# A change to a kernel

A Trainium2 kernel in Tile. Each change is traced through the code before it is run; then its result is given, and at the end why.

## The inputs

From the reference program:

~~~python
D_MODEL = 1024
BATCH = 1
SEQ = 128
DEPTH = 2
DEC_BATCH = 1
DEC_SEQ = 512
PAST_LEN = 128
GRID_W = 64
EPS = 1e-6
GATE_FLOOR = 1e-30
GDN_HEADS = 4
GDN_DK = 64
GDN_DV = 64
GDN_CONV = 5
GDN_CHUNK = 64
GDN_QK = GDN_HEADS * GDN_DK
GDN_W = GDN_HEADS * GDN_DV
GDN_CONV_CH = 2 * GDN_QK + GDN_W
HG_HEADS = 4
HG_DK = 64
HG_DV = 64
HG_CHUNK = 64
HG_QK = HG_HEADS * HG_DK
HG_W = HG_HEADS * HG_DV
MLA_HEADS = 4
MLA_Q_RANK = 384
MLA_KV_RANK = 256
MLA_NOPE = 128
MLA_ROPE = 64
MLA_DV = 128
MLA_QK = MLA_NOPE + MLA_ROPE
MLA_W = MLA_HEADS * MLA_DV
ROPE_BASE = 10000.0
Q_BLOCK = 128
MIX_W = GDN_W + HG_W + MLA_W
IN_SIZES = (GDN_QK, GDN_QK, GDN_W, GDN_W, 2 * GDN_HEADS, 2 * GDN_HEADS,
            HG_QK, HG_W, 2 * HG_QK, HG_W,
            MLA_Q_RANK, MLA_KV_RANK, MLA_ROPE)
IN_DIM = sum(IN_SIZES)
D_FF = -(-8 * D_MODEL // (3 * 256)) * 256
kernel_name = 'hybrid_gdn_hgrn2_mla_diffusion_step'
F32 = jnp.float32
~~~

The reference program's inputs, by name, type and shape:

~~~text
x_prompt: float32 [1, 128, 1024]
x_sample: float32 [1, 512, 1024]
cache_mla_ckv: float32 [1, 2, 128, 256]
cache_mla_krope: float32 [1, 2, 128, 64]
state_gdn: float32 [1, 2, 2, 4, 64, 64]
state_hgrn: float32 [1, 2, 2, 4, 64, 64]
c: float32 [1, 1024]
c_ctx: float32 [1024]
w_ada: float32 [2, 1024, 6144]
b_ada: float32 [2, 6144]
g_pre_mix: float32 [2, 1024]
g_post_mix: float32 [2, 1024]
g_pre_ffn: float32 [2, 1024]
g_post_ffn: float32 [2, 1024]
w_in: float32 [2, 1024, 3024]
w_out: float32 [2, 1024, 1024]
gdn_conv_w: float32 [2, 768, 5]
gdn_a_log: float32 [2, 2, 4]
gdn_dt_bias: float32 [2, 2, 4]
gdn_norm_w: float32 [2, 64]
hgrn_lb: float32 [2, 256]
hgrn_norm_w: float32 [2, 64]
mla_q_norm_w: float32 [2, 384]
mla_w_uq: float32 [2, 384, 768]
mla_kv_norm_w: float32 [2, 256]
mla_w_ukv: float32 [2, 256, 1024]
w_ffn_in: float32 [2, 1024, 5632]
w_ffn_out: float32 [2, 2816, 1024]
~~~

## The kernel

This version passes the check below. Parts that the changes do not touch are left out, as marked.

~~~python
import math
from contextlib import ExitStack
import numpy as np
import concourse.bass as bass
import concourse.tile as tile
from concourse import mybir
F32 = mybir.dt.float32
F32R = mybir.dt.float32r
U32 = mybir.dt.uint32
AF = mybir.ActivationFunctionType
ALU = mybir.AluOpType
AX = mybir.AxisListType
L = 2
D = 1024
KD = 8
TS, TP, TC = 512, 128, 128
NT = TS + TP
HALF = NT // 2
NC = NT // 64
NCS = TS // 64
NFF = 22
EPS = 1e-6
FLOOR = 1e-30
HALVES = ((0, HALF), (HALF, NT), (HALF, TS), (TS, NT))
SEGS = (((0, HALF, 0),), ((HALF, TS, 0), (TS, NT, 1)), ((HALF, TS, 0),), ((TS, NT, 1),))
BASE = (0, HALF, HALF, HALF)
WHOLE = tuple(enumerate(HALVES[:2]))
def local(piece):
    a, b = HALVES[piece]
    return slice(a - BASE[piece], b - BASE[piece])
QSCALE = 192 ** -0.5
HP = (slice(0, 64), slice(64, 128))
BUFS = {"h": 8, "r": 12, "w0": 7, "w1": 7}
NRAW = 7
NSPLIT = 3
WK = 4
SCRATCH = 4096
EPRI = 40000
WPRI = 20000
ORDER = "g0 g1 i0|2*e0 i1+L0|2*m0+e1 P0|f0 a0|m1+f1"
ALAG, BLAG = 3, 1
NSP, NFILL, NPACE = 6, 8, 8
AD0, AD1 = 7, 3
UTAGS = ("w1", "w1", "w1", "h", "h", "r", "r", "r")
SPRI = 5000
NKEEP = 6
GR = (1, 2), (1, 2)
MPRI = 8000
HPRI = 0
KPRI = 0
CPRI = 8000
T_Q, T_K, T_V, T_Z = 0, 1, 2, 3
W_AB = 8
FIRST = ((W_AB, ("g0", "g1")), (T_V, ("g0", "g1")))
W_HG = 9
W_CQ = 19
W_CKV = 22
N_WIN = 24
V_GPM, V_GOM, V_GPF, V_GOF, V_BADA = 0, 8, 16, 24, 32
V_CONV, V_GNW, V_HNW, V_QNW, V_KNW = 80, 110, 111, 112, 115
V_ALOG, V_DT = 117, 121
NVEC = 125
C_ID, C_OBD, C_L, C_U, C_GM, C_LU = 0, 128, 256, 512, 640, 1024
C_SEL, C_PERM, C_DUP = 1152, 1168, 1296
NCST = 1552
def shape_constants():
# ... lines 67 to 69 left out
    same = (p[:, None] // 64) == (p[None, :] // 64)
# ... lines 71 to 79 left out
    for n, b in enumerate((2, 4, 8, 16, 32)):
        blk = (r // (2 * b)) == (q // (2 * b))
        lo = blk & ((r // b) % 2 == 1) & ((q // b) % 2 == 0)
        up = blk & ((r // b) % 2 == 0) & ((q // b) % 2 == 1)
        c[:, C_GM + (n + 1) * 64:C_GM + (n + 2) * 64] = lo | up
        if b == 16:
            c[:, C_LU:C_LU + 64] = lo
            c[:, C_LU + 64:C_LU + 128] = up
    for hp in range(2):
# ... lines 89 to 99 left out
def rope_tables():
    rows = TS // 64
    row = np.repeat(np.arange(rows, dtype=np.float32), 64)
    col = np.tile(np.arange(64, dtype=np.float32), rows)
# ... lines 104 to 109 left out
    st = sn[:, f // 32, f % 16].T * np.where((f // 16) % 2 == 0, -1.0, 1.0)[:, None]
# ... lines 111 to 114 left out
def gview(arr, g):
    return arr[:, g, 0:NCS] if g < 2 else arr[:, :, NCS:NC]
def pview(t, g):
    if g < 2:
        return t.rearrange("p (c t) -> p c t", t=64)
    return t[:, 0:256].rearrange("p (d c t) -> p d c t", d=2, t=64)
def flat3(ap):
    return ap.rearrange("p c t -> p (c t)")
def all_mask(m):
    return m.unsqueeze(2).to_broadcast([128, 2, NC, 64])
def all_scal(s):
    return s.unsqueeze(3).to_broadcast([128, 2, NC, 64])
def units(g):
    if g < 2:
        return [(g, c, c * 64) for c in range(NCS)]
    return [(d, NCS + c, (d * 2 + c) * 64) for d in range(2) for c in range(NC - NCS)]
def two(ap, i0, i1):
    st = i1 - i0
    if st > 0:
        return ap[:, i0:i1 + 1:st]
    return ap[:, i0:(i1 - 1 if i1 > 0 else None):st]
class Builder:
    def __init__(self, ctx, tc, I, O, dbg=None):
        self.tc, self.nc, self.I, self.O = tc, tc.nc, I, O
        self.dbg = dbg
        mk = lambda n, **k: ctx.enter_context(tc.tile_pool(name=n, bufs=1, **k))
# ... lines 141 to 150 left out
    def nm(self, s):
        self.uid += 1
        return f"{s}_{self.uid}"
    def blk(self, shape, dt=F32, tag=None):
        tag = tag or self.btag
        return self.rp.tile(list(shape), dt, tag=tag, name=self.nm(tag), bufs=BUFS[tag])
    def use(self, ptag, btag):
        self.ptag, self.btag = ptag, btag
    def small(self, tag, shape, bufs=1, dt=F32):
        return self.sp.tile(shape, dt, tag=tag, name=self.nm(tag), bufs=bufs)
    def ps(self, shape=(128, 512), tag=None):
        tag = tag or self.ptag
        if tag == "g":
            self.alt = 1 - getattr(self, "alt", 0)
            tag = f"g{self.alt}"
        return self.pp.tile(list(shape), F32, tag=tag, name=self.nm("m"), bufs=2)
    def tap(self, name, ap):
        if self.dbg is not None:
            self.dbg(self.nc, name, ap)
    def setup(self):
        nc, I = self.nc, self.I
        nc.scalar.preload_act_table_set("natural_log_exp_and_others")
        ct = self.small("ct", [128, KD, 2])
        nc.sync.dma_start(out=ct, in_=I["cT"])
        self.cst = self.cp.tile([128, NCST], F32, name="cst")
        nc.sync.dma_start(out=self.cst[:, 0:C_OBD], in_=I["cst"][:, 0:C_OBD])
        self.vec = self.cp.tile([128, L, NVEC], F32, name="vec")
        nc.sync.dma_start(out=self.vec, in_=I["vecs"])
        c = self.cst
        self.ident = c[:, C_ID:C_ID + 128]
        self.obd = c[:, C_OBD:C_OBD + 128]
        self.Lm = c[:, C_L:C_L + 256].rearrange("p (d j) -> p d j", d=2)
        self.U = c[:, C_U:C_U + 128].rearrange("p (d j) -> p d j", d=2)
        self.GM = c[:, C_GM:C_GM + 384].rearrange("p (b j) -> p b j", b=6)
        self.lo16, self.up16 = c[:, C_LU:C_LU + 64], c[:, C_LU + 64:C_LU + 128]
        self.sel = c[:, C_SEL:C_SEL + 16].rearrange("p (h j) -> p h j", h=2)
        self.perm = c[:, C_PERM:C_PERM + 128]
        self.dup = c[:, C_DUP:C_DUP + 256].rearrange("p (r j) -> p r j", r=2)
        self.onesD = self.cp.tile([128, 128], F32, name="onesD")
        nc.vector.memset(self.onesD, 1.0 / D)
        self.epst = self.cp.tile([128, 1], F32, name="epst")
        nc.vector.memset(self.epst, EPS)
        self.onet = self.cp.tile([128, 1], F32, name="onet")
        nc.vector.memset(self.onet, 1.0)
        self.drP = [self.dp.tile([8, 2 * NC, 16, 16], F32, name=f"drP{i}") for i in range(2)]
        self.drT = [self.dp.tile([8, 2 * NC, 16, 16], F32, name=f"drT{i}") for i in range(2)]
        self.xd = [self.dp.tile([128, KD, NT], F32, name=f"xd{i}") for i in range(3)]
        self.mods, self.mod = {}, {}
        e = self.small("ce", [128, KD, 2])
        self.ex(e, ct, AF.Exp, scale=-1.0)
        nc.vector.tensor_scalar_add(e, e, 1.0)
        nc.vector.reciprocal(e, e)
        self.sc = self.cp.tile([128, KD, 32], F32, name="silu_c")
        nc.vector.memset(self.sc, 0.0)
        nc.vector.tensor_tensor(out=self.sc[:, :, 0:2], in0=ct, in1=e, op=ALU.mult)
        lb = self.small("lbe", [128, L, 2])
        nc.sync.dma_start(out=lb, in_=I["lb"])
        mxl = self.small("lbm", [128, 2])
        nc.vector.tensor_tensor(out=mxl, in0=lb[:, 0], in1=lb[:, 1], op=ALU.max)
        for l in range(L):
            nc.vector.tensor_tensor(out=lb[:, l], in0=lb[:, l], in1=mxl, op=ALU.subtract)
        self.ex(lb, lb, AF.Exp)
        sm = self.small("lbs", [128, 2])
        nc.vector.tensor_tensor(out=sm, in0=lb[:, 0], in1=lb[:, 1], op=ALU.add)
        nc.vector.reciprocal(sm, sm)
        self.lb = self.cp.tile([128, L, 2], F32, name="lbounds")
        self.lb1 = self.cp.tile([128, L, 2], F32, name="lbounds1")
        g = self.small("lbg", [128, L, 2])
        for l in range(L):
            nc.vector.tensor_tensor(out=g[:, l], in0=lb[:, l], in1=sm, op=ALU.mult)
        nc.vector.tensor_tensor(out=g[:, 1], in0=g[:, 0], in1=g[:, 1], op=ALU.add)
        for l in range(L):
            nc.vector.tensor_tensor(out=self.lb[:, l], in0=g[:, l], in1=g[:, 0], op=ALU.subtract)
        nc.vector.tensor_scalar(out=self.lb1, in0=self.lb, scalar1=-1.0, scalar2=1.0, op0=ALU.mult, op1=ALU.add)
    def ada(self, l, groups, tag, btag, depth):
        nc, I = self.nc, self.I
        ring = [self.blk([128, 2, 512], tag=btag) for _ in range(depth)]
        unit = 0
        if l not in self.mods:
            self.mods[l] = self.small("mods", [128, 48, 2], bufs=2)
        mods = self.mods[l]
        for ng in groups:
            acc = self.ps(tag=tag)
            for k in range(KD):
                for j in range(4):
                    raw = ring[unit // 2 % depth][:, unit % 2]
                    unit += 1
                    nc.sync.dma_start(out=raw, in_=I["w_ada"][l, ng, k, j])
                    nc.tensor.matmul(acc[32 * j:32 * j + 32, :], lhsT=self.sc[:, k, :], rhs=raw,
                                     start=(k == 0), stop=(k == KD - 1), tile_position=(0, 32 * j))
                    if j % 2 or k + 1 < KD:
                        yield
            row = ring[unit // 2 % depth][:, unit % 2]
            unit += 1
            nc.scalar.activation(row, acc, AF.Copy)
            tp = self.ps(tag=tag)
            for b in range(4):
                nc.tensor.transpose(tp[:, b * 128:(b + 1) * 128], row[:, b * 128:(b + 1) * 128], self.ident)
            tpv = tp.rearrange("p (b j r) -> p b j r", b=4, j=4)
            for b in range(4):
                mv = mods[:, ng * 16:(ng + 1) * 16].rearrange("p (j b) s -> p j b s", b=4)[:, :, b]
                bv = self.vec[:, l, V_BADA + ng * 16:V_BADA + (ng + 1) * 16].rearrange("p (j b) -> p j b", b=4)[:, :, b]
                nc.vector.tensor_tensor(out=mv, in0=tpv[:, b, :, 0:2],
                                        in1=bv.unsqueeze(2).to_broadcast([128, 4, 2]), op=ALU.add)
            self.ada_end(l, ng)
    def start(self, xs, tag, btag, depth):
        nc, I = self.nc, self.I
# ... lines 258 to 262 left out
        for f in range(2):
# ... lines 264 to 280 left out
            G = self.small("mg", [128, 4, 2], bufs=2)
# ... lines 282 to 286 left out
        cr = self.cp.tile([128, 384], F32R, name="cstr")
# ... lines 288 to 291 left out
    def ada_end(self, l, ng):
        nc = self.nc
        mods = self.mods[l]
        def gv(off):
            return self.vec[:, l, off:off + 8].unsqueeze(2).to_broadcast([128, 8, 2])
        def gain(nme, sc, off):
            t = self.small(nme, [128, 8, 2], bufs=2)
            nc.vector.tensor_scalar_add(t, sc, 1.0)
            nc.vector.tensor_tensor(out=t, in0=t, in1=gv(off), op=ALU.mult)
            return t
        def gate(nme, gt, off):
            t = self.small(nme, [128, 8, 2], bufs=2)
            nc.vector.tensor_tensor(out=t, in0=gt, in1=gv(off), op=ALU.mult)
            return t
# ... lines 306 to 312 left out
        if ng == 2:
            m["G2"] = gain("G2", mods[:, 32:40], V_GPF)
            m["P2"] = gate("P2", mods[:, 40:48], V_GOF)
    def ex(self, dst, src, f, **kw):
        i = self.nc.scalar.activation(dst, src, f, **kw)
        if self.tab is not None:
            self.after(i, self.tab)
        self.exps.append(i)
        return i
    def silu(self, dst, src, wait=True):
        i = self.nc.scalar.activation(dst, src, AF.Silu)
        for e in self.exps if wait else ():
            self.after(i, e)
        self.silus.append(i)
        return i
    def retable(self):
        self.tab = self.nc.scalar.preload_act_table_set("natural_log_exp_and_others")
        for e in self.silus:
            self.after(self.tab, e)
        self.exps, self.silus = [], []
    def after(self, inst, earlier):
        dep = mybir.DependencyInfo(mybir.DependencyClass.NoSync, mybir.DependencyReason.DATA)
        self.tc.add_manual_dep(inst.ins, earlier.ins.name, dep, reason="activation table order")
    def rstd_from(self, dst, src, scale=1.0):
        self.ex(dst, src, AF.Ln, bias=self.epst, scale=scale)
        self.ex(dst, dst, AF.Exp, scale=-0.5)
    def stat(self, btag):
        return self.blk([128, 4, HALF], tag=btag)
    def stat_add(self, st, src, k, sl=slice(0, HALF)):
        nc = self.nc
        t = st[:, 1 + k % 2, sl] if k else st[:, 0, sl]
        nc.scalar.activation(t, src, AF.Square)
        if k:
            nc.vector.tensor_tensor(out=st[:, 0, sl], in0=st[:, 0, sl], in1=t, op=ALU.add)
    def stat_end(self, st, tag, sl=slice(0, HALF)):
        ps = self.ps((128, sl.stop - sl.start), tag)
        self.nc.tensor.matmul(ps, lhsT=self.onesD, rhs=st[:, 0, sl], start=True, stop=True)
        rs = st[:, 3, sl]
        self.rstd_from(rs, ps)
        return rs
    def wide(self, btag, dt=F32):
        ts = [self.blk([128, 4, HALF], dt, btag) for _ in range(2)]
        return lambda k: ts[k // 4][:, k % 4]
    def x_load(self, src, half, btag):
        a, b = HALVES[half]
        ts = [self.blk([128, 4, HALF], tag=btag) for _ in range(2)]
        for g in range(2):
            self.nc.sync.dma_start(out=ts[g], in_=src[:, 4 * g:4 * g + 4, a:b])
        return ts, (lambda k: ts[k // 4][:, k % 4])
    def x_store(self, dst, half, ts):
        a, b = HALVES[half]
        for g in range(2):
            self.nc.sync.dma_start(out=dst[:, 4 * g:4 * g + 4, a:b], in_=ts[g])
    def unit(self, x, half, tag, btag):
        st = self.stat(btag)
        for k in range(KD):
            self.stat_add(st, x(k), k)
        rs = self.stat_end(st, tag)
        for k in range(KD):
            self.nc.vector.tensor_tensor(out=x(k), in0=x(k), in1=rs, op=ALU.mult)
    def modulate(self, x, h, G, sh, half, k0):
        nc = self.nc
        h0 = HALVES[half][0]
        for i in range(4):
            xk, hk, lk = x(k0 + i), h[0](k0 + i), h[1](k0 + i)
            for (a, b, s) in SEGS[half]:
                v, hi = xk[:, a - h0:b - h0], hk[:, a - h0:b - h0]
                nc.scalar.activation(hi, v, AF.Identity, bias=sh[:, i, s:s + 1], scale=G[:, i, s:s + 1])
                nc.vector.tensor_scalar(out=v, in0=v, scalar1=G[:, i, s:s + 1], scalar2=sh[:, i, s:s + 1], op0=ALU.mult, op1=ALU.add)
            nc.vector.tensor_tensor(out=lk, in0=xk, in1=hk.bitcast(F32), op=ALU.subtract)
    def norm_mod(self, x, st, G, sh, half, tag):
        nc = self.nc
        rs = self.stat_end(st, tag)
        hi_, lo_ = self.wide("h", F32R), self.wide("h", F32R)
        h0 = HALVES[half][0]
        for k in range(KD):
            u = self.small("u", [128, HALF], bufs=2)
            for (a, b, s) in SEGS[half]:
                a, b = a - h0, b - h0
                nc.vector.scalar_tensor_tensor(out=u[:, a:b], in0=x(k)[:, a:b], scalar=G[:, k, s:s + 1],
                                               in1=rs[:, a:b], op0=ALU.mult, op1=ALU.mult)
            for (a, b, s) in SEGS[half]:
                a, b = a - h0, b - h0
                hi, lo = hi_(k)[:, a:b], lo_(k)[:, a:b]
                nc.scalar.activation(hi, u[:, a:b], AF.Identity, bias=sh[:, k, s:s + 1])
                nc.vector.scalar_tensor_tensor(out=lo, in0=u[:, a:b], scalar=sh[:, k, s:s + 1],
                                               in1=hi.bitcast(F32), op0=ALU.add, op1=ALU.subtract)
        return hi_, lo_
    def norm_quads(self, ts, st, G, sh, half, tag, own):
        nc = self.nc
        rs = self.stat_end(st, tag)
        h0 = HALVES[half][0]
        parts = []
        for g in range(2):
            for i in range(4):
                k = 4 * g + i
                for (a, b, s) in SEGS[half]:
                    v = ts[g][:, i, a - h0:b - h0]
                    nc.vector.scalar_tensor_tensor(out=v, in0=v, scalar=G[:, k, s:s + 1], in1=rs[:, a - h0:b - h0],
                                                   op0=ALU.mult, op1=ALU.mult)
                    nc.scalar.activation(v, v, AF.Identity, bias=sh[:, k, s:s + 1])
            parts.append(self.quad(ts[g], "h"))
        return parts
    def quad(self, src, btag):
        hi, lo = self.blk([128, 4, HALF], F32R, btag), self.blk([128, 4, HALF], F32R, btag)
        self.split(hi, lo, src)
        return hi, lo
    def combine(self, t0, t1, tags):
        nc = self.nc
        (a11, a12), (a21, a22) = t0, t1
        op = lambda o, a, b, f=ALU.subtract: nc.vector.tensor_tensor(out=o, in0=a, in1=b, op=f)
        op(a22, a21, a22)
        n1 = self.quad(a22, tags[0])
        op(a21, a11, a21)
        op(a11, a22, a11)
        n2 = self.quad(a11, tags[1])
        n3 = self.quad(a21, tags[2])
        op(a12, a12, a11, ALU.add)
        return n1, n2, n3, self.quad(a12, tags[3])
    def seven(self, l, n, A, u, prev, tmp):
        nc = self.nc
        W = self.I["w_ffi"]
        A11, A12, A22, n1, n2, n3, s4 = A
        with self.tc.high_priority(offset=WPRI):
            raw = []
            for j, g in ((0, 0), (1, 0), (1, 1), (0, 1)):
                r = self.wp.tile([128, WK * 128], F32, tag="raw", name=self.nm("raw"), bufs=NRAW)
                nc.sync.dma_start(out=r.rearrange("p (k n) -> p k n", n=128), in_=W[l, 2 * n + j][:, 4 * g:4 * g + 4])
                raw.append(r)
        b0, b1, b2, b3 = raw
        def operand(r):
            wh = self.wp.tile([128, WK, 128], F32R, tag="wh", name=self.nm("wh"), bufs=NSPLIT)
            wl = self.wp.tile([128, WK, 128], F32R, tag="wl", name=self.nm("wl"), bufs=NSPLIT)
            self.split(wh, wl, r.rearrange("p (k n) -> p k n", n=128))
            return wh, wl
        def add(o, a, b):
            nc.vector.tensor_tensor(out=o, in0=a, in1=b, op=ALU.add)
        def product(ps, a, w, first):
            i = 0
            for e, f in ((0, 0), (0, 1), (1, 0)):
                for k in range(4):
                    nc.tensor.matmul(ps, lhsT=w[e][:, k], rhs=a[f][:, k], start=first and i == 0, stop=i == 11,
                                     skip_group_check=not first)
                    i += 1
        ps = lambda t: self.pp.tile([128, HALF], F32, tag=t, name=self.nm("g"), bufs=2)
        first = lambda: self.tc.high_priority(offset=EPRI)
        weight = lambda: self.tc.high_priority(offset=WPRI)
        X, Z, Wp = ps("g0"), ps("g1"), ps("c1")
# ... lines 461 to 463 left out
        with first():
            nc.scalar.activation(tmp[:, 0], X, AF.Copy)
        with weight():
            add(b0, b0, b1)
            t1 = operand(b0)
        product(Z, n1, t1, True)
        with first():
            nc.scalar.activation(tmp[:, 2], Z, AF.Copy)
        if prev is not None:
            prev()
        with weight():
            add(b0, b0, b2)
            t2 = operand(b0)
        product(X, n2, t2, False)
        with first():
            nc.scalar.activation(tmp[:, 1], X, AF.Copy)
        with weight():
            w21 = operand(b3)
        product(Wp, A12, w21, True)
        with first():
            nc.vector.tensor_tensor(out=tmp[:, 0], in0=tmp[:, 0], in1=Wp, op=ALU.add)
        self.silu(tmp[:, 0], tmp[:, 0], False)
        with weight():
            w22 = operand(b2)
            add(b1, b1, b2)
        product(Z, s4, w22, False)
        with first():
            nc.vector.tensor_tensor(out=tmp[:, 1], in0=Z, in1=tmp[:, 1], op=ALU.subtract)
        nc.vector.tensor_tensor(out=u[:, 0:HALF], in0=tmp[:, 0], in1=tmp[:, 1], op=ALU.mult)
        with weight():
            t3 = operand(b1)
            add(b0, b0, b3)
        product(X, n3, t3, False)
        with first():
            nc.vector.tensor_tensor(out=tmp[:, 2], in0=tmp[:, 2], in1=X, op=ALU.subtract)
        def last():
            with weight():
                t4 = operand(b0)
            product(X, A22, t4, False)
            self.silu(tmp[:, 3], X, False)
            nc.vector.tensor_tensor(out=u[:, HALF:NT], in0=tmp[:, 3], in1=tmp[:, 2], op=ALU.mult)
        return last
    def post_norm(self, x, y, st, P, piece, tag, nxt=None):
        nc = self.nc
        sl = local(piece)
        rs = self.stat_end(st, tag, sl)
        for k in range(KD):
            for (a, b, s) in SEGS[piece]:
                v = y(k)[:, a - BASE[piece]:b - BASE[piece]]
                nc.vector.scalar_tensor_tensor(out=v, in0=v, scalar=P[:, k, s:s + 1], in1=st[:, 3, a - BASE[piece]:b - BASE[piece]],
                                               op0=ALU.mult, op1=ALU.mult)
            nc.vector.tensor_tensor(out=x(k)[:, sl], in0=x(k)[:, sl], in1=y(k)[:, sl], op=ALU.add)
            if nxt is not None:
                self.stat_add(nxt, x(k), k)
    def split(self, hi, lo, src):
        self.nc.scalar.activation(hi, src, AF.Copy)
        self.nc.vector.tensor_tensor(out=lo, in0=src, in1=hi.bitcast(F32), op=ALU.subtract)
    def weights(self, dram, nk, keep=None, again=False):
        nc = self.nc
        with self.tc.high_priority(offset=WPRI):
            raw = self.wp.tile([128, WK * 128], F32, tag="raw", name=self.nm("raw"), bufs=NRAW)
            wh = self.wp.tile([128, WK, 128], F32R, tag="wh", name=self.nm("wh"), bufs=NSPLIT)
            wl = keep if keep is not None else self.wp.tile([128, WK, 128], F32R, tag="wl", name=self.nm("wl"), bufs=NSPLIT)
            r3 = raw.rearrange("p (k n) -> p k n", n=128)
            nc.sync.dma_start(out=r3[:, :nk], in_=dram)
            if again:
                nc.scalar.activation(wh[:, :nk], r3[:, :nk], AF.Copy)
            else:
                self.split(wh[:, :nk], wl[:, :nk], r3[:, :nk])
        return wh, wl
    def gemm_acc(self, ps, dram, rhs, nk, k0, keep=None, again=False):
        n = min(WK, nk - k0)
        wh, wl = self.weights(dram[:, k0:k0 + n], n, None if keep is None else keep[:, k0:k0 + n], again)
        for k in range(n):
            kk = k0 + k
            for i, (w, e) in enumerate(((wh, 0), (wh, 1), (wl, 0))):
                for h in ps:
                    self.nc.tensor.matmul(ps[h], lhsT=w[:, k], rhs=rhs(e, kk, h),
                                          start=(kk == 0 and i == 0), stop=(kk == nk - 1 and i == 2))
    def gemm_ps(self, halves, tags=("g0", "g1")):
        return {h: self.pp.tile([128, HALVES[h][1] - HALVES[h][0]], F32, tag=tags[h % 2], name=self.nm("g"), bufs=2) for h in halves}
    def gemm(self, dram, rhs, nk, halves=(0, 1), keep=None, again=False):
        ps = self.gemm_ps(halves)
        for k0 in range(0, nk, WK):
            self.gemm_acc(ps, dram, rhs, nk, k0, keep, again)
        return ps
    def out(self, ps, dst):
        for h, p in ps.items():
            a, b = HALVES[h]
            self.nc.scalar.activation(dst[:, a:b], p, AF.Copy)
    def log_sigmoid(self, dst, src, t):
        nc = self.nc
        nc.scalar.activation(t, src, AF.Abs)
        self.ex(t, t, AF.Exp, scale=-1.0)
        self.ex(t, t, AF.Ln, bias=self.onet)
        nc.vector.scalar_tensor_tensor(out=dst, in0=src, scalar=0.0, in1=t, op0=ALU.min, op1=ALU.subtract)
    def gates(self, l, ps):
        nc = self.nc
        mkab = self.mkab
        for h, (a, b) in WHOLE:
            nc.scalar.activation(mkab[0:80, a:b], ps[h][0:80], AF.Copy)
        ab = self.ps((128, NC, 8))
        for c in range(NC):
# ... lines 567 to 570 left out
        def bc(ap):
            return ap.unsqueeze(2).to_broadcast([128, 4, NC])
        xa = self.small("ga_x", [128, 2, 4, NC])
        nc.vector.tensor_tensor(out=xa[:, 0], in0=abv[:, 0], in1=bc(self.vec[:, l, V_DT:V_DT + 4]), op=ALU.add)
        nc.vector.tensor_scalar_mul(xa[:, 1], abv[:, 1], -1.0)
        t = self.small("ga_t", [128, 2, 4, NC])
        nc.scalar.activation(t, xa, AF.Abs)
        self.ex(t, t, AF.Exp, scale=-1.0)
        self.ex(t, t, AF.Ln, bias=self.onet)
        nc.vector.scalar_tensor_tensor(out=t, in0=xa, scalar=0.0, in1=t, op0=ALU.max, op1=ALU.add)
        beta = self.small("beta", [128, 4, NC])
        self.ex(beta, t[:, 1], AF.Exp, scale=-1.0)
        na = self.small("ga_n", [128, 4])
        self.ex(na, self.vec[:, l, V_ALOG:V_ALOG + 4], AF.Exp)
# ... lines 585 to 608 left out
    def conv(self, l, ps, j, cb, acc):
        nc = self.nc
        for a in (0, TS + 2, NT + 4):
            nc.gpsimd.memset(cb[:, a:a + 2], 0.0)
        nc.scalar.activation(cb[:, 2:2 + HALF], ps[0], AF.Copy)
        nc.scalar.activation(cb[:, 2 + HALF:2 + TS], ps[1][:, 0:TS - HALF], AF.Copy)
        nc.scalar.activation(cb[:, 4 + TS:4 + NT], ps[1][:, TS - HALF:HALF], AF.Copy)
        w = lambda i: self.vec[:, l, V_CONV + j * 5 + i:V_CONV + j * 5 + i + 1]
        nc.vector.tensor_scalar_mul(acc, cb[:, 0:NT + 2], w(0))
        for i in range(1, 5):
            nc.vector.scalar_tensor_tensor(out=acc, in0=cb[:, i:i + NT + 2], scalar=w(i), in1=acc, op0=ALU.mult, op1=ALU.add)
# ... lines 620 to 679 left out
    def gdn_main(self, l, pr, KQ, VT):
# ... lines 681 to 684 left out
        E = self.blk([128, 2, NC, 64])
        EG = self.blk([128, 2, NC, 64])
# ... lines 687 to 706 left out
        P = self.blk([128, 2, NC, 64])
# ... lines 708 to 728 left out
        LN, W = lanes[:80, 0], lanes[:80, 1]
        lanes2 = self.blk([128, 2, 2, 16, 16])
        A = lanes2[:80, 0]
# ... lines 732 to 734 left out
        X = self.blk([128, 2, NC, 64])
# ... lines 736 to 753 left out
        K_, V = KQ[:, 1], VT[:, 0].rearrange("p (c t) -> p c t", t=64)
        self.token_major([lambda i: KQ[:, 0, 2 * i:2 * i + 2].rearrange("p c t -> p (c t)"), lambda i: VT[:, 0, i * 128:i * 128 + 128]], [K_, V])
        QD = EG
        PZ = self.blk([128, 2, NC, 64])
# ... lines 758 to 761 left out
        Y = self.blk([128, 2, NC, 64])
        nc.vector.transpose(flat(Y), flat(X))
        TR = self.blk([128, 2, NC, 64])
# ... lines 765 to 782 left out
        R = self.blk([128, 2, NC, 64])
# ... lines 784 to 804 left out
        SH = self.blk([128, 2, NC, 64])
        VN = self.blk([128, 2, NC, 64])
# ... lines 807 to 809 left out
        bt = btail.rearrange("p d c -> p (d c)")
# ... lines 811 to 866 left out
        w0 = W_HG + pr * 5
# ... lines 868 to 873 left out
        ps = inp(w0 + 4, halves)
        for half in halves:
# ... lines 876 to 879 left out
    def hgrn_main(self, l, pr, qv, f):
        nc = self.nc
        Q, VT = qv[:, 0], qv[:, 1]
        lb, lb1 = self.lb[:, l, pr:pr + 1], self.lb1[:, l, pr:pr + 1]
        grp = ((0, NCS), (NCS, NC))
        QP = self.blk([128, 2, NT])
        KS = self.blk([128, 2, NT])
        nc.scalar.activation(QP, f, AF.Abs)
        self.ex(QP, QP, AF.Exp, scale=-1.0)
        self.ex(QP, QP, AF.Ln, bias=self.onet)
        nc.vector.scalar_tensor_tensor(out=KS, in0=f, scalar=0.0, in1=QP, op0=ALU.max, op1=ALU.add)
        nc.vector.scalar_tensor_tensor(out=f, in0=f, scalar=0.0, in1=QP, op0=ALU.min, op1=ALU.subtract)
        self.ex(KS, KS, AF.Exp, scale=-1.0)
        self.ex(f, f, AF.Exp)
        nc.scalar.activation(KS, KS, AF.Copy, scale=lb1)
        nc.scalar.activation(f, f, AF.Identity, scale=lb1, bias=lb)
        nc.vector.tensor_scalar_max(f, f, FLOOR)
        AV = self.blk([128, 2, NC, 64])
        att, VK = AV[:, 0], AV[:, 1]
        KT = self.blk([128, 2, NC, 64])
        self.token_major([lambda i: VT[:, i * 128:i * 128 + 128]], [VK])
        def halves_of(t, c, h, b):
            v = t[h, 0, c * 64:c * 64 + 64]
            return bass.AP(v.tensor, v.offset, [[v.ap[0][0], 64], [2 * b, 32 // b], [NT + b, 2], [1, b]])
# ... lines 904 to 932 left out
        for bi in range(6):
            b = 1 << bi
            KM = pair[:, 1 - bi % 2]
# ... lines 936 to 940 left out
            T = prod[b]
# ... lines 942 to 951 left out
        SH = self.blk([128, 2, NC, 64])
# ... lines 953 to 989 left out
    def rms_tiles(self, l, raw, off, ss):
        nc = self.nc
        n = len(raw)
        for a, b in HALVES[:2]:
            ps = self.ps((128, HALF), "g")
            nc.tensor.matmul(ps, lhsT=self.onesD, rhs=ss[:, a:b], start=True, stop=True)
            rs = ss[:, a:b]
            self.rstd_from(rs, ps, scale=float(D) / (n * 128))
            for k in range(n):
                nc.vector.scalar_tensor_tensor(out=raw[k][:, a:b], in0=raw[k][:, a:b], scalar=self.vec[:, l, off + k:off + k + 1],
                                               in1=rs, op0=ALU.mult, op1=ALU.mult)
    def mla_raw(self, l, ml, inp, sums):
        nc = self.nc
        for raw, w0, off, ss in ((ml[0], W_CKV, V_KNW, sums[:, 0]), (ml[1], W_CQ, V_QNW, sums[:, 1])):
# ... lines 1004 to 1017 left out
    def mla_proj(self, l, ckv, cq):
        nc = self.nc
        I = self.I
# ... lines 1021 to 1054 left out
        V = [self.blk([128, 2, 512], tag="r") for j in range(3)]
# ... lines 1056 to 1069 left out
        for h in range(4):
            wh, wl = self.weights(I["w_uk"][l, h], 2)
            ps = [self.pp.tile([128, n], F32, tag=f"g{j}", name=self.nm("g"), bufs=2) for j, n in enumerate((TS, TC + TP))]
# ... lines 1073 to 1084 left out
        for kt in range(6):
            ps = self.pp.tile([128, 512], F32, tag=f"g{kt % 2}", name=self.nm("g"), bufs=2)
# ... lines 1087 to 1106 left out
        lo = self.blk([128, 2, NT], F32R, "r")
# ... lines 1108 to 1121 left out
    def attention(self, l, state, mix, heads):
# ... lines 1123 to 1126 left out
        def scores(i, h, qt):
# ... lines 1128 to 1130 left out
            P = ring["P"][:, i % 2]
# ... lines 1132 to 1160 left out
        def spread(i, h, qt, P):
            if i % 2 == 0:
                ring["T"] = self.blk([128, 2, NT], tag="h")
            PT = ring["T"][:, i % 2]
# ... lines 1165 to 1202 left out
    def silu_mul(self, fs, pa, pb):
        nc = self.nc
        for h in pa:
            a, b = HALVES[h]
            u = self.small("su", [128, HALF], bufs=2)
            self.silu(u, pa[h], False)
            nc.vector.tensor_tensor(out=u, in0=u, in1=pb[h], op=ALU.mult)
            self.split(fs[:, 0, a:b], fs[:, 1, a:b], u)
    def chain(self, job, steps):
        pace, names = job.split("*") if "*" in job else ("1", job)
        def run():
            for x in names.split("+"):
                g = steps[x[0]](int(x[1]))
                if g is not None:
                    yield from g
        return int(pace), run()
    def together(self, jobs):
        runs = [[n, g, (self.ptag, self.btag)] for n, g in jobs]
        while runs:
            for r in list(runs):
                self.use(*r[2])
                for _ in range(r[0]):
                    if next(r[1], runs) is runs:
                        runs.remove(r)
                        break
                r[2] = (self.ptag, self.btag)
    def layer(self, l, h):
        nc, I = self.nc, self.I
# ... lines 1231 to 1233 left out
        if l == 0:
            for n, tags in FIRST:
                pre[n] = self.gemm_ps((0, 1), tags)
            for k0 in range(0, KD, WK):
                for n in pre:
                    self.gemm_acc(pre[n], I["w_in"][l, n], hv, KD, k0)
        inp = lambda n, halves=(0, 1): pre.pop(n) if n in pre else self.gemm(I["w_in"][l, n], hv, KD, halves)
        filler = self.ada(l, GR[l], "c1", "w1", AD0)
        fill = lambda n: [next(filler, None) for _ in range(n)]
        rb = lambda shape: self.blk(shape, tag="r")
# ... lines 1244 to 1246 left out
        if l > 0:
            hg[0] = rb([128, 2, NT])
            hs[0] = (rb([128, 2, NT]), rb([128, 2, NT]), hg[0][:, 0])
            for _ in self.hgrn_raw(l, 0, inp, hs[0], (0,)):
                pass
        self.use("c0", "w0")
        self.gates(l, inp(W_AB))
        terms, gd, mix, st, mb = [None] * 4, [None] * 2, [None] * 8, [None, None], []
        def gdn(pr):
            self.use(f"c{pr}", f"w{pr}")
            gd[pr] = (rb([128, 2, NC, 64]), rb([128, 2, NT]))
            self.gdn_raw(l, pr, inp, *gd[pr])
            if pr == 0:
                fill(100)
            terms[pr] = self.gdn_main(l, pr, *gd[pr])
        def gdn_end(pr):
            self.use(f"c{pr}", f"w{pr}")
            KQ, VT = gd[pr]
            yield from self.mix_out(VT[:, 0], terms[pr])
            mix[pr] = self.finish_mixer(VT[:, 0], VT[:, 1], self.vec[:, l, V_GNW:V_GNW + 1], f"w{pr}")
        def mla_in():
            r = mb or [rb([128, 2, NT]) for _ in range(2)]
            st[0] = [r[0][:, 0], r[0][:, 1]], [r[1][:, 0], r[1][:, 1], r2[:, 0]]
            yield from self.mla_raw(l, st[0], inp, rb([128, 2, NT]))
        def mla():
            self.use("g", "h")
            st[1] = yield from self.mla_proj(l, *st[0])
        def hgrn_in(pr):
            if hs[pr] is None:
                if hg[0] is None:
                    hg[0] = rb([128, 2, NT])
                hs[pr] = (rb([128, 2, NT]), rb([128, 2, NT]), hg[0][:, pr])
                if not mb:
                    mb.extend(rb([128, 2, NT]) for _ in range(2))
                yield from self.hgrn_raw(l, pr, inp, hs[pr], (0, 1))
            else:
                yield from self.hgrn_raw(l, pr, inp, hs[pr], (1,))
        def hgrn(pr):
            self.use(f"c{pr}", f"w{pr}")
            terms[2 + pr] = yield from self.hgrn_main(l, pr, hs[pr][0], hs[pr][1])
        def hgrn_end(pr):
            self.use(f"c{pr}", f"w{pr}")
            yield from self.mix_out(hs[pr][0][:, 0], terms[2 + pr])
            mix[2 + pr] = self.finish_mixer(hs[pr][0][:, 0], hs[pr][2], self.vec[:, l, V_HNW:V_HNW + 1], f"w{pr}")
        steps = {"g": gdn, "e": gdn_end, "i": hgrn_in, "m": hgrn, "f": hgrn_end, "L": lambda n: mla_in(), "P": lambda n: mla(),
                 "a": lambda n: self.attention(l, st[1], mix, range(4))}
        for group in ORDER.split():
            self.together([self.chain(job, steps) for job in group.split("|")])
        mr = lambda e, k, s: mix[k][:, e, HALVES[s][0]:HALVES[s][1]]
        h2, xs = [None, None], [None, None]
        keep = [self.blk([128, KD, 128], F32R, "h") for _ in range(NKEEP)]
        xin = I["xT"] if l == 0 else self.xd[2 * l - 1]
        for s in range(2):
            tag, bt = f"c{s}", ("w1", "r")[s]
            y = self.wide(bt)
            sy = self.stat(bt)
            for n in range(KD):
                ps = self.gemm(I["w_out"][l, n], mr, KD, (s,), keep[n] if n < NKEEP else None, s > 0 and n < NKEEP)
                nc.scalar.activation(y(n), ps[s], AF.Copy)
                self.stat_add(sy, y(n), n)
            ts, x = self.x_load(xin, s, bt)
            sx = self.stat(bt)
            self.post_norm(x, y, sy, m["P1"], s, tag, sx)
            self.x_store(self.xd[2 * l], s, ts)
            xs[s] = ts
            h2[s] = self.norm_quads(ts, sx, m["G2"], m["sh2"], s, tag, bt)
        fs = [self.blk([128, 2, NT], F32R, "w0") for n in range(NSP)]
        ffi = lambda n, halves: self.gemm(I["w_ffi"][l, n], lambda e, k, s: h2[s][k // 4][e][:, k % 4], KD, halves)
        filler = self.ada(l + 1, tuple(g for g in range(3) if g not in GR[l + 1]), "c0", "r", AD1) if l + 1 < L else iter(())
        for halves in ((0,), (1,)):
            for n in range(NSP):
                pa = ffi(2 * n, halves)
                pb = ffi(2 * n + 1, halves)
                with self.tc.high_priority(offset=SPRI if 0 in halves else 0):
                    self.silu_mul(fs[n], pa, pb)
                if n == 0 and 1 in halves:
                    combos = self.combine(xs[0], xs[1], ("w1", "r", "w1", "r"))
        A = (h2[0][0], h2[0][1], h2[1][1]) + combos
        last, us = None, []
        for i, n in enumerate(range(NSP, NFF)):
            if i % 2 == 0:
                pair = self.blk([128, 2, NT], tag=UTAGS[i // 2])
            us.append(pair[:, i % 2])
            last = self.seven(l, n, A, us[-1], last, rb([128, 4, HALF]))
            if n >= NFILL:
                fill(NPACE)
        last()
        fill(100)
        self.retable()
        for u, tag in zip(us, ["w0"] * (7 - NSP) + ["r"] * 4 + ["w1"] * 7 + ["r"] * 4):
            fs.append(self.blk([128, 2, NT], F32R, tag))
            self.split(fs[-1][:, 0], fs[-1][:, 1], u)
        ys = [self.wide("r") for s in range(2)]
        sy = [self.stat(("h", "w0")[s]) for s in range(2)]
        ffo = lambda n, halves: self.gemm(I["w_ffo"][l, n], lambda e, k, s: fs[k][:, e, HALVES[s][0]:HALVES[s][1]], NFF, halves)
        nl = self.mod.get(l + 1)
        hn, xs = [None, None], {}
        for pieces, ns in (((0, 1), range(4)),) + tuple(((q,), range(4, KD)) for q in (0, 1)):
            for n in ns:
                ps = ffo(n, pieces)
                for q in pieces:
                    s, sl = min(q, 1), local(q)
                    nc.scalar.activation(ys[s](n)[:, sl], ps[q], AF.Copy)
                    self.stat_add(sy[s], ys[s](n)[:, sl], n, sl)
            if len(pieces) == 2:
                continue
            q = pieces[0]
            s = min(q, 1)
            tag, bt = f"c{s}", ("h", "w0")[s]
            if s not in xs:
                xs[s] = self.x_load(self.xd[2 * l], s, bt)
            ts, x = xs[s]
            if nl is None:
                self.post_norm(x, ys[s], sy[s], m["P2"], q, tag)
                a, b = HALVES[q]
                for g in range(2):
                    nc.sync.dma_start(out=self.O["yT"][:, 4 * g:4 * g + 4, a:b], in_=ts[g][:, :, local(q)])
            else:
                sx = self.stat(bt)
                self.post_norm(x, ys[s], sy[s], m["P2"], q, tag, sx)
                self.x_store(self.xd[2 * l + 1], s, ts)
                hn[s] = self.norm_mod(x, sx, nl["G1"], nl["sh1"], s, tag)
        return hn
    def run(self):
        self.setup()
        xs = [self.x_load(self.I["xT"], s, "r")[1] for s in range(2)]
        for s in range(2):
            self.unit(xs[s], s, f"c{s}", "w1")
        h = self.start(xs, "c0", "w0", 7)
        for l in range(L):
            h = self.layer(l, h)
def body(tc, I, O, dbg=None):
    with ExitStack() as ctx:
        Builder(ctx, tc, I, O, dbg).run()
def layout(inp):
    f = {k: np.asarray(v) for k, v in inp.items()}
    a = {}
    x = np.concatenate([f["x_sample"][0], f["x_prompt"][0]], axis=0)
    a["xT"] = x.T.reshape(KD, 128, NT).transpose(1, 0, 2)
    cc = np.stack([f["c"][0], f["c_ctx"]], axis=1)
    a["cT"] = cc.reshape(KD, 128, 2).transpose(1, 0, 2)
    a["w_ada"] = f["w_ada"].reshape(L, KD, 128, 3, 4, 512).transpose(0, 3, 1, 4, 2, 5)
    def vec(n, cols):
        return f[n].reshape(L, cols, 128).transpose(2, 0, 1)
    def dup(v):
        return np.concatenate([v, v], axis=1).T[:, :, None]
    cw = f["gdn_conv_w"].reshape(L, 6, 128, 5).transpose(2, 0, 1, 3).reshape(128, L, 30)
    def perhead(v):
        o = v.reshape(L, 2, 2, 2).transpose(3, 0, 2, 1).reshape(2, L, 4)
        return np.repeat(o, 64, axis=0)
# ... lines 1397 to 1404 left out
    o = 0
    for n, s in (("gq", 256), ("gk", 256), ("gv", 256), ("gz", 256), ("ga", 8), ("gb", 8), ("hq", 256), ("hi", 256),
                 ("hf", 512), ("hg", 256), ("cq", 384), ("ckv", 256), ("kr", 64)):
        off[n] = (o, s)
        o += s
    def take(n, i0, n_):
        return w[:, :, off[n][0] + i0:off[n][0] + i0 + n_]
# ... lines 1412 to 1416 left out
    for pr in range(2):
        cols += [take("hq", pr * 128, 128), take("hf", pr * 128, 128), take("hf", 256 + pr * 128, 128),
                 take("hi", pr * 128, 128), take("hg", pr * 128, 128)]
    cols += [take("cq", k * 128, 128) for k in range(3)] + [take("ckv", k * 128, 128) for k in range(2)]
    def tiles(m):
        l, k, n = m.shape
        return m.reshape(l, k // 128, 128, n // 128, 128).transpose(0, 3, 2, 1, 4)
# ... lines 1424 to 1436 left out
    def st(v):
        return v[0].reshape(L, 2, 2, 2, 64, 64).transpose(0, 3, 4, 1, 2, 5).reshape(L, 128, 2, 2, 64)
# ... lines 1439 to 1443 left out
_OUTS = {"yT": (128, KD, NT), "ckv": (L, 128, 2, TP), "kr": (L, 64, TP), "gst": (L, 128, 2, 2, 64), "hst": (L, 128, 2, 2, 64)}
def results(r):
    y = np.asarray(r["yT"]).transpose(2, 1, 0).reshape(NT, D)
    ckv = np.asarray(r["ckv"]).transpose(0, 3, 2, 1).reshape(1, L, TP, 256)
    kr = np.asarray(r["kr"]).transpose(0, 2, 1)[None]
    def st(v):
        return np.ascontiguousarray(np.asarray(v).reshape(L, 2, 64, 2, 2, 64).transpose(0, 3, 4, 1, 2, 5).reshape(1, L, 2, 4, 64, 64))
    return (np.ascontiguousarray(y[None, TS:]), np.ascontiguousarray(y[None, :TS]), np.ascontiguousarray(ckv),
            np.ascontiguousarray(kr), st(r["gst"]), st(r["hst"]))
def kernel(**inputs):
# ... lines 1454 to 1456 left out
    arrays, I, O = {}, {}, {}
    for name, a in layout(inputs).items():
        arrays[f"in_{name}_dram"] = a
        I[name] = nc.dram_tensor(f"in_{name}_dram", a.shape, mybir.dt.from_np(a.dtype), kind="ExternalInput").ap()
    for name, shape in _OUTS.items():
        O[name] = nc.dram_tensor(f"out_{name}_dram", shape, F32, kind="ExternalOutput").ap()
# ... lines 1463 to 1467 left out
~~~

## The check

Each version is built for the chip and then run in the instruction-level simulator with its race detector on. The run must end, and the outputs must be finite and agree with the reference within bounds. A version can fail by a data race, a semaphore race, a deadlock, NaN or inf, wrong values, a read of memory that it has not written, or a refusal by the build. The simulator fills memory that was never written with NaN and refuses most reads of bytes that still belong to an earlier tile. Tile gives a tile its slot at its first write; tiles of one tag take their slots in the order in which the code first writes them, while other ready work may be reordered; a deadlock over slots is found when the kernel is built. The race detector takes semaphore waits and drains, with what follows from them, as order. Queue order serves between TensorE's matmuls and transposes, except in the row-tile case below; on another engine it does not order a compute instruction's write after an earlier compute instruction's read, whatever the distance. It also counts as data races, when nothing orders them, two engines on one PSUM bank and 32-partition quadrant, reads included; two matmuls from different row tiles of one tiling mode into one bank and quadrant; and two Pool instructions in which different Q7 cores both read or both write the same 16 partitions, the cores being counted from each operand's start partition. A wait on an engine's compute instruction covers its earlier compute instructions. Most reads of SBUF or PSUM bytes last written under another tensor's name are refused, padding included.

## Change 1, to the kernel above

~~~diff
--- before.py
+++ after.py
@@ -39,9 +39,9 @@
 WPRI = 20000
 ORDER = "g0 g1 i0|2*e0 i1+L0|2*m0+e1 P0|f0 a0|m1+f1"
 ALAG, BLAG = 3, 1
-NSP, NFILL, NPACE = 6, 8, 8
+NSP, NFILL, NPACE = 5, 7, 8
 AD0, AD1 = 7, 3
-UTAGS = ("w1", "w1", "w1", "h", "h", "r", "r", "r")
+UTAGS = ("w1", "w1", "w1", "h", "h", "r", "r", "r", "w0")
 SPRI = 5000
 NKEEP = 6
 GR = (1, 2), (1, 2)
@@ -380,37 +380,20 @@
                 nc.scalar.activation(hi, v, AF.Identity, bias=sh[:, i, s:s + 1], scale=G[:, i, s:s + 1])
                 nc.vector.tensor_scalar(out=v, in0=v, scalar1=G[:, i, s:s + 1], scalar2=sh[:, i, s:s + 1], op0=ALU.mult, op1=ALU.add)
             nc.vector.tensor_tensor(out=lk, in0=xk, in1=hk.bitcast(F32), op=ALU.subtract)
-    def norm_mod(self, x, st, G, sh, half, tag):
-        nc = self.nc
-        rs = self.stat_end(st, tag)
-        hi_, lo_ = self.wide("h", F32R), self.wide("h", F32R)
-        h0 = HALVES[half][0]
-        for k in range(KD):
-            u = self.small("u", [128, HALF], bufs=2)
-            for (a, b, s) in SEGS[half]:
-                a, b = a - h0, b - h0
-                nc.vector.scalar_tensor_tensor(out=u[:, a:b], in0=x(k)[:, a:b], scalar=G[:, k, s:s + 1],
-                                               in1=rs[:, a:b], op0=ALU.mult, op1=ALU.mult)
-            for (a, b, s) in SEGS[half]:
-                a, b = a - h0, b - h0
-                hi, lo = hi_(k)[:, a:b], lo_(k)[:, a:b]
-                nc.scalar.activation(hi, u[:, a:b], AF.Identity, bias=sh[:, k, s:s + 1])
-                nc.vector.scalar_tensor_tensor(out=lo, in0=u[:, a:b], scalar=sh[:, k, s:s + 1],
-                                               in1=hi.bitcast(F32), op0=ALU.add, op1=ALU.subtract)
-        return hi_, lo_
-    def norm_quads(self, ts, st, G, sh, half, tag, own):
+    def norm_quads(self, xs, ts, st, G, sh, half, tag):
         nc = self.nc
         rs = self.stat_end(st, tag)
         h0 = HALVES[half][0]
         parts = []
         for g in range(2):
+            for i in (0, 2):
+                nc.vector.tensor_tensor(out=ts[g][:, i:i + 2], in0=xs[g][:, i:i + 2],
+                                        in1=rs.unsqueeze(1).to_broadcast([128, 2, HALF]), op=ALU.mult)
             for i in range(4):
                 k = 4 * g + i
                 for (a, b, s) in SEGS[half]:
                     v = ts[g][:, i, a - h0:b - h0]
-                    nc.vector.scalar_tensor_tensor(out=v, in0=v, scalar=G[:, k, s:s + 1], in1=rs[:, a - h0:b - h0],
-                                                   op0=ALU.mult, op1=ALU.mult)
-                    nc.scalar.activation(v, v, AF.Identity, bias=sh[:, k, s:s + 1])
+                    nc.scalar.activation(v, v, AF.Identity, bias=sh[:, k, s:s + 1], scale=G[:, k, s:s + 1])
             parts.append(self.quad(ts[g], "h"))
         return parts
     def quad(self, src, btag):
@@ -503,18 +486,23 @@
             self.silu(tmp[:, 3], X, False)
             nc.vector.tensor_tensor(out=u[:, HALF:NT], in0=tmp[:, 3], in1=tmp[:, 2], op=ALU.mult)
         return last
-    def post_norm(self, x, y, st, P, piece, tag, nxt=None):
-        nc = self.nc
-        sl = local(piece)
-        rs = self.stat_end(st, tag, sl)
-        for k in range(KD):
-            for (a, b, s) in SEGS[piece]:
-                v = y(k)[:, a - BASE[piece]:b - BASE[piece]]
-                nc.vector.scalar_tensor_tensor(out=v, in0=v, scalar=P[:, k, s:s + 1], in1=st[:, 3, a - BASE[piece]:b - BASE[piece]],
-                                               op0=ALU.mult, op1=ALU.mult)
-            nc.vector.tensor_tensor(out=x(k)[:, sl], in0=x(k)[:, sl], in1=y(k)[:, sl], op=ALU.add)
+    def scaled(self, y, st, ps, P, n, half):
+        for (a, b, s) in SEGS[half]:
+            a, b = a - BASE[half], b - BASE[half]
+            self.nc.scalar.activation(y[:, a:b], ps[:, a:b], AF.Copy, scale=P[:, n, s:s + 1])
+        self.stat_add(st, ps, n)
+    def post_norm(self, xs, ys, st, tag, nxt=None, out=None):
+        nc = self.nc
+        rs = self.stat_end(st, tag)
+        for k in range(0, KD, 2):
+            x, y = (t[k // 4][:, k % 4:k % 4 + 2] for t in (xs, ys))
+            nc.vector.tensor_tensor(out=y, in0=y, in1=rs.unsqueeze(1).to_broadcast([128, 2, HALF]), op=ALU.mult)
+            nc.vector.tensor_tensor(out=x, in0=x, in1=y, op=ALU.add)
             if nxt is not None:
-                self.stat_add(nxt, x(k), k)
+                for i in range(2):
+                    self.stat_add(nxt, x[:, i], k + i)
+            if out is not None:
+                nc.sync.dma_start(out=out[:, k:k + 2], in_=x)
     def split(self, hi, lo, src):
         self.nc.scalar.activation(hi, src, AF.Copy)
         self.nc.vector.tensor_tensor(out=lo, in0=src, in1=hi.bitcast(F32), op=ALU.subtract)
@@ -1298,18 +1286,17 @@
         xin = I["xT"] if l == 0 else self.xd[2 * l - 1]
         for s in range(2):
             tag, bt = f"c{s}", ("w1", "r")[s]
-            y = self.wide(bt)
+            y = [self.blk([128, 4, HALF], tag=bt) for _ in range(2)]
             sy = self.stat(bt)
             for n in range(KD):
                 ps = self.gemm(I["w_out"][l, n], mr, KD, (s,), keep[n] if n < NKEEP else None, s > 0 and n < NKEEP)
-                nc.scalar.activation(y(n), ps[s], AF.Copy)
-                self.stat_add(sy, y(n), n)
+                self.scaled(y[n // 4][:, n % 4], sy, ps[s], m["P1"], n, s)
             ts, x = self.x_load(xin, s, bt)
             sx = self.stat(bt)
-            self.post_norm(x, y, sy, m["P1"], s, tag, sx)
+            self.post_norm(ts, y, sy, tag, sx)
             self.x_store(self.xd[2 * l], s, ts)
-            xs[s] = ts
-            h2[s] = self.norm_quads(ts, sx, m["G2"], m["sh2"], s, tag, bt)
+            xs[s] = y
+            h2[s] = self.norm_quads(ts, y, sx, m["G2"], m["sh2"], s, tag)
         fs = [self.blk([128, 2, NT], F32R, "w0") for n in range(NSP)]
         ffi = lambda n, halves: self.gemm(I["w_ffi"][l, n], lambda e, k, s: h2[s][k // 4][e][:, k % 4], KD, halves)
         filler = self.ada(l + 1, tuple(g for g in range(3) if g not in GR[l + 1]), "c0", "r", AD1) if l + 1 < L else iter(())
@@ -1333,39 +1320,33 @@
         last()
         fill(100)
         self.retable()
-        for u, tag in zip(us, ["w0"] * (7 - NSP) + ["r"] * 4 + ["w1"] * 7 + ["r"] * 4):
+        for u, tag in zip(us, ["w0"] + ["r"] * 4 + ["w1"] * 7 + ["r"] * 4 + ["w0"] * (6 - NSP)):
             fs.append(self.blk([128, 2, NT], F32R, tag))
             self.split(fs[-1][:, 0], fs[-1][:, 1], u)
-        ys = [self.wide("r") for s in range(2)]
+        ys = [[self.blk([128, 4, HALF], tag="r") for _ in range(2)] for s in range(2)]
         sy = [self.stat(("h", "w0")[s]) for s in range(2)]
         ffo = lambda n, halves: self.gemm(I["w_ffo"][l, n], lambda e, k, s: fs[k][:, e, HALVES[s][0]:HALVES[s][1]], NFF, halves)
         nl = self.mod.get(l + 1)
-        hn, xs = [None, None], {}
+        hn = [None, None]
         for pieces, ns in (((0, 1), range(4)),) + tuple(((q,), range(4, KD)) for q in (0, 1)):
             for n in ns:
                 ps = ffo(n, pieces)
-                for q in pieces:
-                    s, sl = min(q, 1), local(q)
-                    nc.scalar.activation(ys[s](n)[:, sl], ps[q], AF.Copy)
-                    self.stat_add(sy[s], ys[s](n)[:, sl], n, sl)
+                for s in pieces:
+                    self.scaled(ys[s][n // 4][:, n % 4], sy[s], ps[s], m["P2"], n, s)
             if len(pieces) == 2:
                 continue
-            q = pieces[0]
-            s = min(q, 1)
+            s = pieces[0]
             tag, bt = f"c{s}", ("h", "w0")[s]
-            if s not in xs:
-                xs[s] = self.x_load(self.xd[2 * l], s, bt)
-            ts, x = xs[s]
+            ts, x = self.x_load(self.xd[2 * l], s, bt)
             if nl is None:
-                self.post_norm(x, ys[s], sy[s], m["P2"], q, tag)
-                a, b = HALVES[q]
-                for g in range(2):
-                    nc.sync.dma_start(out=self.O["yT"][:, 4 * g:4 * g + 4, a:b], in_=ts[g][:, :, local(q)])
+                a, b = HALVES[s]
+                self.post_norm(ts, ys[s], sy[s], tag, out=self.O["yT"][:, :, a:b])
             else:
                 sx = self.stat(bt)
-                self.post_norm(x, ys[s], sy[s], m["P2"], q, tag, sx)
+                self.post_norm(ts, ys[s], sy[s], tag, sx)
                 self.x_store(self.xd[2 * l + 1], s, ts)
-                hn[s] = self.norm_mod(x, sx, nl["G1"], nl["sh1"], s, tag)
+                p = self.norm_quads(ts, ys[s], sx, nl["G1"], nl["sh1"], s, tag)
+                hn[s] = [lambda k, e=e, p=p: p[k // 4][e][:, k % 4] for e in range(2)]
         return hn
     def run(self):
         self.setup()
~~~

### Trace

1. Hunks in order.
 - Constants: `NSP, NFILL, NPACE = 5, 7, 8`, and `UTAGS` gains a ninth entry `"w0"`.
 - `norm_mod` goes. `norm_quads` now takes a source `xs` and a destination `ts`, with the gain in the ScalarE scale.
 - `scaled` is new: PSUM goes to `y` with scale P, and the square for `st` is taken from PSUM. `post_norm` works on pairs of columns and may store to `out`.
 - The w_out part of `layer`: `y` is a list of two tiles, `xs[s] = y`, and normed values land in `y` (tags w1 and r).
 - The ffo part: a new tag list for the split loop, `ys` as lists in r, `scaled` instead of copy plus square, `x_load` per half, and `norm_quads` for the next layer.

2. Sizes. A block `[128, 4, HALF]` is 4*320*4 = 5120 bytes per partition, and `[128, 2, NT]` is 2*640*4 = 5120. Slot counts are unchanged (`BUFS = {"h": 8, "r": 12, "w0": 7, "w1": 7}`), so SBUF space does not grow.

3. Are the operands of `scaled` legal? `activation(y[:, a:b], ps[:, a:b], AF.Copy, scale=P[:, n, s:s + 1])` has a `[128,1]` scale pointer. The passing code has `nc.scalar.activation(KS, KS, AF.Copy, scale=lb1)` with the same form. The Trainium skill's ScalarE page allows per-partition pointer operands and PSUM sources. For half 1, SEGS gives (320,512,0) and (512,640,1), minus BASE 320: 0:192 and 192:320, which tile the 320 columns. The square reads the unscaled `ps`, so the statistic is that of the unscaled y, as before. Legal, and the algebra holds.

4. `post_norm` pairs: k = 0, 2, 4, 6 gives tile k//4 and columns 0:2, 2:4, then the second tile. `rs.unsqueeze(1).to_broadcast([128, 2, HALF])` has 320 columns, matching. y*P*rs + x equals the old result. `out[:, k:k + 2]` covers yT's eight blocks once, over a:b. No column is missed.

5. `norm_quads(ts, y, ...)`: `xs` is the loaded x, and `ts` is y. Each pair of y is overwritten with x*rs; then ScalarE applies G*v + sh in place. Who reads y later? `combine(xs[0], xs[1], ...)` wants the normed h, and `xs[s] = y` now holds it. The x_store still reads the unnormed x tile. Values agree.

6. Slots in the w_out part: s=0 takes y 2, sy 1, ts 2, sx 1 in w1, in the same first-write order as before. Two tiles survive to `combine`: y instead of ts. s=1 does the same in r. The counts match the old code; what else lives in w1 depends on unprinted `finish_mixer` lines, which the hunk leaves alone.

7. FFN indices with NSP = 5: `fs` starts with five w0 tiles (n = 0..4). The loop `range(NSP, NFF)` has 17 trips, i = 0..16. Pairs are made at even i: i=0 gives UTAGS[0] (w1), i=8 gives UTAGS[4] (h), i=16 gives UTAGS[8], `"w0"`. So nine pairs: w1 three, h two, r three, w0 one. The last uses only `pair[:, 0]`. No index error.

8. The split loop's tags: `["w0"] + ["r"] * 4 + ["w1"] * 7 + ["r"] * 4 + ["w0"] * (6 - NSP)` is 1+4+7+4+1 = 17, matching `us`. So us[0] goes to fs[5] in w0; us[1..4] to fs[6..9] in r; us[5..11] to w1; us[12..15] to r; us[16] to fs[21] in w0. All 22 fs exist by name.

9. Does w0, with seven slots, hold these? First writes in code order: fs[0], fs[1], fs[2], fs[3], fs[4] (5 live); the pair of us[16], written by `u` in `seven` and `last` (6 live); fs[5] (7 live); then fs[21], the eighth.
 What could be released before fs[21]'s first write, `self.nc.scalar.activation(hi, src, AF.Copy)` with src = us[16]?
 - The pair of us[16] has its last readers in this very split: the activation, and the subtraction that reads src again. It cannot be released beforehand.
 - fs[0..4] and fs[5] are read by `ffo(n, pieces)` for n = 0..3 with both halves and n = 4..7 per half. Their last reader is the gemm for n = 7, half 1.

10. Could the ffo matmuls run ahead and free fs[0]? Each gemm accumulates over 22 k-tiles and ends at `stop=(kk == nk - 1 ...)`, with kk = 21, which reads fs[21]. Its PSUM tile is read out only after that. `gemm_ps` gives g0 and g1 `bufs=2`, so at most two groups per tag can be open before one closes. Half 0 needs eight groups and half 1 needs eight. Thus n = 7 can never start before fs[21] is written, and fs[0..5] stay held. The cycle is closed: fs[21] waits for a w0 slot, every w0 holder waits for fs[21] directly or through ffo. Reordering other ready work does not break it.

11. Did the old code have the same count? Old NSP = 6: fs[0..5] plus one `"w0"` from `7 - NSP` is seven, and no pair lived in w0 (eight UTAGS entries, 16 u's). It fitted exactly, so the eighth holder is new.

12. One more w0 tenant: `sy[1] = self.stat("w0")`. Formerly its squares read `ys[s](n)[:, sl]` in SBUF, so they could wait for fs to be released while the copy emptied PSUM. Now `self.stat_add(st, ps, n)` reads the PSUM tile itself. Even without step 9, the seven fs tiles in w0 would keep sy[1] from a slot, hence keep g1's two PSUM slots from being released after n = 0 and n = 1, while fs needs n = 7 to finish. This is a second, independent cycle of the same kind.

13. Remaining places: r in the split takes 8 fs plus 4 ys = 12 with its pairs read out first, as before. The `lambda k, e=e, p=p` binds its defaults, so hn[s] keeps the right half. sx and the x tiles in h come after the gemms; nothing there fails earlier.

14. Weighing: operands, indices and values hold up. Slot order over w0 forms a wait cycle on every schedule already in layer 0: eight tiles must be live in seven slots, with a second cycle through sy[1] and PSUM behind it. The build's slot allocation should meet it before any simulation, so the forecast is a deadlock.

Verdict before the run: it deadlocks (chance of passing: 4 in 100).

### Result

The version deadlocked.

~~~text
DeadlockException: Deadlock detected!
Tile w1_1814_11892 (needed by I-11900, InstDMACopy from kernel.py::238) is waiting for a slot of tag 'w1' of pool 'region' (bufs=7); all of that tag's slots are held by w1_1444_9531, w1_1445_9534, w1_1446_9537, w1_1447_9540, w1_1448_9543, w1_1449_9546, w1_1450_9549.
Tile w0_1455_9564 (needed by I-9565, InstActivation from kernel.py::507) is waiting for a slot of tag 'w0' of pool 'region' (bufs=7); all of that tag's slots are held by w0_1414_9358, w0_1439_9516, w0_886_6263, w0_887_6264, w0_888_6265, w0_889_6266, w0_890_6267.
Tile wh_1508_9958 (needed by I-9961, InstActivation from kernel.py::507) is waiting for a slot of tag 'wh' of pool 'weights' (bufs=3); all of that tag's slots are held by wh_1480_9726, wh_1500_9901, wh_1505_9928.
Tile g_1502_9925 (needed by I-9933, InstMatmult from kernel.py::529) is waiting for a slot of tag 'g0' of pool 'psum' (bufs=2); all of that tag's slots are held by g_1462_9573, g_1482_9748.
Tile g_1503_9926 (needed by I-9934, InstMatmult from kernel.py::529) is waiting for a slot of tag 'g1' of pool 'psum' (bufs=2); all of that tag's slots are held by g_1463_9574, g_1483_9749.
Tile raw_1530_10164 (needed by I-10167, InstDMACopy from kernel.py::516) is waiting for a slot of tag 'raw' of pool 'weights' (bufs=7); all of that tag's slots are held by raw_1507_9957, raw_1510_9987, raw_1513_10017, raw_1516_10047, raw_1519_10077, raw_1524_10104, raw_1527_10134.
If the tiles on a line above must be live at the same time, raise bufs= for their tag or give some of them another tag.
  line 1444, in kernel: with tile.TileContext(nc) as tc:
~~~

## Trying a fix

Step 9 found it: w0_1455 is fs[21]; its holders are w0_886 to w0_890 (fs[0..4]), w0_1414 (the us[16] pair) and w0_1439 (fs[5]). Moving fs[21] to h, idle by then, also leaves a w0 slot for the sy[1] of step 12.

~~~diff
--- before.py
+++ after.py
@@ -1321,5 +1321,5 @@
         fill(100)
         self.retable()
-        for u, tag in zip(us, ["w0"] + ["r"] * 4 + ["w1"] * 7 + ["r"] * 4 + ["w0"] * (6 - NSP)):
+        for u, tag in zip(us, ["w0"] + ["r"] * 4 + ["w1"] * 7 + ["r"] * 4 + ["h"] * (6 - NSP)):
             fs.append(self.blk([128, 2, NT], F32R, tag))
             self.split(fs[-1][:, 0], fs[-1][:, 1], u)
~~~

After the last product the six h tiles of A are free, so fs[21] gets a slot; its split frees the us[16] pair, and sy[1] becomes the seventh w0 tile. New risk: h now sees fs[21], sy[0], two x tiles, sx and four split tiles, nine for eight slots. But sy[0] ends in post_norm, before the splits, and fs[21] ends before half 1's. Layer 1 is untried, so a hidden fault remains possible. Chance of passing: 86 in 100.

The patched version passed the check.

The run confirms that the patched version builds and passes in both layers; it was not run on a chip. The patch cures the fault for the check: the last tile of `fs` gets a slot outside `w0`, and all of the change stays. It gives up one `h` slot until the half 1 gemms end, so half 0's x and split tiles have less room to overlap. No run tested the `sy[1]` cycle alone, and no other printed place needs mending.

## Why change 1 failed

A tile keeps its slot until its last access, and a first write that also reads another tile of the same tag needs a slot besides that tile's. The rule is the slot rule in the message, with the count that `blk` passes as `bufs=BUFS[tag]`. Before the change, `w0` held six `fs` tiles and one more from `7 - NSP`, with no source pair among them, and the squares for `sy[1]` read SBUF copies, so they held no PSUM slot.

On a chip. The build stops while the instructions are being ordered, so no program exists and nothing reaches a chip.

The trace in hindsight. Steps 8 to 11 decided it, with a count of eight `w0` tiles against seven slots.

Step 13 is false in "sx and the x tiles in h come after the gemms": in the code they follow the half 0 gemms, and the half 1 gemms n = 4 to 7 come later; for s = 1 the tag is `w0`. The verdict does not rest on it.

Step 12's second cycle, sy[1] in `w0`, is real by the code, though the message does not show it separately. The patched version leaves sy[1] in `w0` and passes, because only six `fs` tiles are left there. Step 6 left `w1` open over `finish_mixer`; the patched version keeps the w_out part as changed and passes, so `w1` has room there.

To carry over. When a change moves tiles to another slot tag, count per tag the tiles whose last access cannot run until the next first write of that tag has run, directly or through other slots, including the source tile that this very write reads; they must leave that write a slot. A last access that merely stands later in the code, and does not depend on that write, directly or through other work, by data, by slots and their order, or by a fixed engine order, a barrier or a control-flow block, closes no cycle. When a copy out of PSUM is replaced by a direct reader, check that the reader's own output has a slot.
